# A change to a kernel

A Trainium2 kernel in raw Bass. Each change is traced through the code before it is run; then its result is given, and at the end why.

## The inputs

From the reference program:

~~~python
D_MODEL = 1024
BATCH = 1
SEQ = 1024
DEPTH = 1
HEAD_DIM = 64
D_MIX = D_MODEL
SSM_GROUP = 16
SSM_WIDTH = D_MIX // 4
SSM_GROUPS = SSM_WIDTH // SSM_GROUP
SSM_STATE = 64
DSA_HEADS = (D_MIX - SSM_WIDTH) // (2 * HEAD_DIM)
FOX_HEADS = DSA_HEADS
DSA_WIDTH = DSA_HEADS * HEAD_DIM
FOX_WIDTH = FOX_HEADS * HEAD_DIM
DSA_PATTERNS = ((128, 1), (512, 4), (2048, 16))
DSA_BLOCK = 128
FOX_BLOCK = 128
D_FF = ((8 * D_MODEL // 3 + 255) // 256) * 256
IN_SIZES = (SSM_WIDTH, 3 * DSA_WIDTH, 3 * FOX_WIDTH, FOX_HEADS)
N_IN = sum(IN_SIZES)
RMS_EPS = 1e-6
kernel_name = 'hybrid_s5_dilated_fox_block'
_drawn_inputs = setup_inputs
def setup_inputs(seed: int = 0) -> dict:
    key = jax.random.key(seed)
    ks = jax.random.split(key, 24)
    f32 = jnp.float32
    L, D, G, P, C = DEPTH, D_MODEL, SSM_GROUPS, SSM_STATE, SSM_GROUP
    def nrm(k, shape, scale):
        return jax.random.normal(k, shape, f32) * scale
    def gain(k, shape):
        return 1.0 + 0.02 * jax.random.normal(k, shape, f32)
    n_idx = jnp.arange(P, dtype=f32)
    return {
        'x': jax.random.normal(ks[0], (BATCH, SEQ, D), f32),
        'g_pre_mix': gain(ks[1], (L, D)),
        'w_in': nrm(ks[2], (L, D, N_IN), D ** -0.5),
        'b_f': 1.0 + 3.0 * jax.random.uniform(ks[3], (L, FOX_HEADS), f32),
        'ssm_log_dt': jax.random.uniform(ks[4], (L, G), f32, math.log(1e-3), math.log(1e-1)),
        'ssm_a_re': -0.5 + 0.01 * jax.random.normal(ks[5], (L, G, P), f32),
        'ssm_a_im': math.pi * n_idx + 0.01 * jax.random.normal(ks[6], (L, G, P), f32),
        'ssm_b_re': nrm(ks[7], (L, G, P, C), (2 * C) ** -0.5),
        'ssm_b_im': nrm(ks[8], (L, G, P, C), (2 * C) ** -0.5),
        'ssm_c_re': nrm(ks[9], (L, G, C, P), (2 * P) ** -0.5),
        'ssm_c_im': nrm(ks[10], (L, G, C, P), (2 * P) ** -0.5),
        'ssm_d': nrm(ks[11], (L, SSM_WIDTH), 1.0),
        'w_glu': nrm(ks[12], (L, SSM_WIDTH, SSM_WIDTH), SSM_WIDTH ** -0.5),
        'b_glu': nrm(ks[13], (L, SSM_WIDTH), 0.01),
        'g_mix': gain(ks[14], (L, D_MIX)),
        'w_out': nrm(ks[15], (L, D_MIX, D), D_MIX ** -0.5),
        'g_post_mix': gain(ks[16], (L, D)),
        'g_pre_ffn': gain(ks[17], (L, D)),
        'w_gate_up': nrm(ks[18], (L, D, 2 * D_FF), D ** -0.5),
        'w_down': nrm(ks[19], (L, D_FF, D), D_FF ** -0.5),
        'g_post_ffn': gain(ks[20], (L, D)),
    }
def setup_inputs(seed=0):
    import zlib
    import numpy as np
    out = dict(_drawn_inputs(seed))
    spreads = {}
    factors = {'ssm_a_re': 8.0,
     'ssm_b_re': 3.358,
     'ssm_b_im': 3.402,
     'ssm_c_re': 3.332,
     'ssm_c_im': 3.374,
     'b_glu': 8.0,
     'g_mix': 3.541,
     'g_post_mix': 3.493,
     'g_pre_ffn': 3.466,
     'g_post_ffn': 5.126}
    for name, (base, spread) in spreads.items():
        noise = np.random.default_rng([zlib.crc32(name.encode()), seed]).standard_normal(out[name].shape)
        drawn = base * np.exp(spread * noise) if base else spread * noise
        out[name] = __import__('jax').numpy.asarray(drawn.astype(out[name].dtype))
    for name, factor in factors.items():
        out[name] = (out[name] * factor).astype(out[name].dtype)
    return out
~~~

## The kernel

This version passes the check below. Parts that the changes do not touch are left out, as marked.

~~~python
import math
from contextlib import ExitStack
import numpy as np
import concourse.bass as bass
from concourse import mybir
P = 128
D = 1024
SEQ = 1024
KT = D // P
NT = SEQ // P
HALF = 512
DH = 64
NH = 6
SSM_W = 256
G, CH, ST = 16, 16, 64
TS = 8
NC = SEQ // TS
NJ = G // 2
ATT_W = NH * DH
D_FF = 2816
FT = D_FF // P
KH = FT // 2
NCONV = 3
NPAIR = FT - NCONV
OPERANDS = ("A11", "S2", "A12", "S3", "S1", "A22", "S4")
SUMS = ("S1", "S2", "S3", "S4")
A_KEPT = ("A11", "A12", "A22", "S2", "S3", "S4", "S1")
B_KEPT = ("T1", "T3", "T4", "T2")
DOWN = (("A11", "B11"), ("S2", "T2"), ("S3", "T3"), ("S1", "T1"), ("A22", "T4"), ("S4", "B22"), ("A12", "B21"))
STEPS = len(DOWN) * KH
RAWS, SLOTS = 5, 12
VW = 256
VF = VW + NH
NV = 2 * ATT_W // VW
EPS = 1e-6
MASKED = -1e30
QB = 2
UNITS = NT // QB
ORDER = (3, 0, 2, 1)
PLACE = tuple(ORDER.index(g) for g in range(UNITS))
LNC_W = SEQ - P + QB * P
PCS = UNITS * (UNITS + 1) // 2
PR_W = P * NT * (NT + 1) // 2
def before(**steps):
    out, total = {}, 0
    for name, n in steps.items():
# ... lines 47 to 56 stand in the diff
class NormSemaphores:
    def __init__(self, sem, name):
        self.sums = sem(name + "_sums")
        self.mean = sem(name + "_mean")
        self.seed = sem(name + "_seed")
        self.rstd = sem(name + "_rstd")
class TileNormSemaphores:
    def __init__(self, sem, name):
        self.sums = sem(name + "_sums")
        self.mean = sem(name + "_mean")
        self.seed = sem(name + "_seed")
def block_kernel(nc, x_t, x_tok, gains, gain_rows, w_u, w_f, w_v, w_stream, w_out, w_down, s_par, s_bc, rows,
                 w_glu, b_f, lnc_dram, out_t):
    f32, f32r, bf16 = mybir.dt.float32, mybir.dt.float32r, mybir.dt.bfloat16
    ALU, ACT, AX = mybir.AluOpType, mybir.ActivationFunctionType, mybir.AxisListType
    ctx = ExitStack()
    with ctx:
        qk_dram = nc.dram_tensor("qk_scratch", (2, 4, NH // 2, P, SEQ), f32, kind="Internal").ap()
        v_dram = nc.dram_tensor("v_scratch", (2 * NH, P, NT, DH), f32, kind="Internal").ap()
        cum_dram = nc.dram_tensor("cum_scratch", (NH, SEQ), f32, kind="Internal").ap()
        hid_dram = nc.dram_tensor("hid_scratch", (len(A_KEPT), KH, P, HALF), f32, kind="Internal").ap()
        wd_dram = nc.dram_tensor("wd_scratch", (len(B_KEPT), KH, P, HALF), f32, kind="Internal").ap()
        first_dram = nc.dram_tensor("first_scratch", (P, 2, SEQ), f32, kind="Internal").ap()
        r_dram = nc.dram_tensor("r_scratch", (SEQ,), f32, kind="Internal").ap()
        x2_dram = nc.dram_tensor("x2_scratch", (P, NT, D), f32, kind="Internal").ap()
        qk_heads = qk_dram.rearrange("x a c (b d) n -> x a (c b) d n", b=2)
        def sem(name):
            return ctx.enter_context(nc.semaphore(name))
        def sem_list(name, n):
            return [sem(f"{name}{i}") for i in range(n)]
# ... lines 87 to 99 left out
        v_in, v_high_done, v_split, v_mm, v_scaled, v_out = (sem(n) for n in (
            "v_in", "v_high_done", "v_split", "v_mm", "v_scaled", "v_out"))
        f_mm, f_act, f_dve, cum_out = (sem(n) for n in ("f_mm", "f_act", "f_dve", "cum_out"))
        qk_high, qk_low, qk_out = sem("qk_high"), sem("qk_low"), sem_list("qk_out", 2)
        par_act, par_dve, powers, tz_in = (sem(n) for n in ("par_act", "par_dve", "powers", "tz_in"))
        s5_pe, s5_act, s5_dve, s5_pool = (sem(n) for n in ("s5_pe", "s5_act", "s5_dve", "s5_pool"))
# ... lines 106 to 159 left out
        r2 = region("hidden_region", 64 * KB,
                    [("uh", [P, KT, SSM_W], f32r), ("ul", [P, KT, SSM_W], f32r), ("u_raw", [P, KT, SSM_W], f32),
                     ("skip_acc", [P, SEQ], f32), ("vh", [P, 2, KT, VF], f32r), ("vl", [P, 2, KT, VF], f32r)],
                    [("dre", [P, NJ, TS + 1, CH], f32), ("dim", [P, NJ, TS + 1, CH], f32),
                     ("ere", [P, NJ, NC], f32), ("eim", [P, NJ, NC], f32), ("pt", [P, 2, NJ, (TS + 1) * CH], f32),
                     ("ut", [P, G, NC], f32),
                     ("tz", [P, G, P], f32), ("mt", [P, 2, NJ, P], f32), ("mb", [P, 2, NJ, P], f32),
# ... lines 167 to 182 left out
        dre, dim_, ere, eim, ut, tz, mt, mb, pt, wg, row = (r2[n] for n in
            ("dre", "dim", "ere", "eim", "ut", "tz", "mt", "mb", "pt", "wg", "row"))
# ... lines 185 to 187 left out
        r3 = region("sum_region", 32 * KB,
                    [("xt", [P, KT, SEQ], f32)],
                    [("vst", [P, NV, NT, VW], f32)],
                    [("hs", [P, 2, NJ, NC], f32), ("qk_hi", [P, 2, SEQ], f32r), ("qko", [P, 2, SEQ], f32),
                     ("yn", [P, TS, SSM_W], f32)],
# ... lines 193 to 201 left out
        xt, vst, hs, qk_hi, qk_lo, qko, yn, fz, ya, xr, xu, t1_hi, t1_lo, t4_hi, t4_lo, z = (r3[n] for n in
            ("xt", "vst", "hs", "qk_hi", "qk_lo", "qko", "yn", "fz", "ya", "xr", "xu", "t1_hi", "t1_lo", "t4_hi", "t4_lo",
             "z"))
        t1_raw, t4_raw = r3["t1_raw"], r3["t4_raw"]
        r4 = region("chunk_region", 24 * KB + 4 * TS * (SSM_W + NH) + 64,
                    [("w_hi", [P, 2, KT, P], f32r), ("w_lo", [P, 2, KT, P], f32r), ("w_raw", [P, 2, KT, P], f32),
                     ("ug", [P, G, TS, CH], f32), ("fl", [P, NT, NH], f32)],
# ... lines 209 to 221 left out
        ident = sb("ident", [P, P])
        ident2 = sb("ident2", [P, DH])
        ident_b = sb("ident_b", [P, P], bf16)
        mask_b = sb("mask_b", [P, P], bf16)
        ones = sb("ones", [P, P])
        sp = sb("sp", [P, 24, NJ])
        bc = sb("bc", [P, 4, NJ, CH])
        bbar = sb("bbar", [P, 2, NJ, CH])
        tb = sb("tb", [P, 2, NJ, CH])
        pw = sb("pw", [P, 2, TS + 1, NJ])
        pw_back = sb("pw_back", [P, 2, TS, NJ])
        warm = sb("warm", [P, 16])
        rn = sb("rn", [P, 4, 2 * NT])
        nm = sb("nm", [P, UNITS, QB])
        den = sb("den", [P, UNITS, QB])
        rden = sb("rden", [P, 2, QB])
        wp = sb("wp", [P, 2, 8, NJ])
        ssy = sb("ssy", [P, 4, 3 * NT])
        zs = sb("zs", [P, 3, NT, 6])
        bfs = sb("bfs", [NH, 1])
        f_raw = sb("f_raw", [P, KT, NH])
        ps = ctx.enter_context(nc.psum_tensor("ps", [P, 8, HALF], f32))
        (LDT, AR, AI, DT, ARDT, TH, DEC, RHO, KR, RR, SN, SH, CS, ABR, ABI, M1, MAG, CR, CI, TA, TB_, T1, T2,
         TC) = range(24)
        def q(n):
            return sp[:, n, :]
        GAIN_PRE, GAIN_MIX = range(2)
        ss = mb
        op_hi_c = op_hi[:].rearrange("p k (c t) -> p k t c", t=TS)
# ... lines 251 to 257 stand in the diff
        ssy_flat = ssy[:].rearrange("p a n -> p (a n)")
        v_raw = w_raw[:].rearrange("p s k n -> p (s k n)").rearrange("p (k n) -> p k n", n=VW)
        def half(h):
            return slice(h * HALF, (h + 1) * HALF)
        def token_rows(m):
            return xq[:, m, :] if m < 4 else xt[:, m - 4, :]
        def rows_at(m):
            return (xq_in[m], 16) if m < 4 else (x_in[m - 4], 32)
        SSM_MIX = [(k, h) for k in range(SSM_W // P) for h in range(2)]
        ATT_MIX = ((2, 6, 4), (6, 8, 5))
        def tok(m):
            return slice(m * P, (m + 1) * P)
        SSM_BANK = (2, 3, 6, 7)
        EARLY = 2
        def ssm_bank(n):
            return ps[:, SSM_BANK[n], :].rearrange("p (t c) -> p t c", t=4)
        def h_block(k, h):
            return [(x[:, 4 * k:4 * k + 4, half(h)]) for x in (op_hi, ol)]
        B11, B12, B21, B22 = h_block(0, 0), h_block(0, 1), h_block(1, 0), h_block(1, 1)
        MOVING = {"A11": B11, "S2": (t2_hi, t2_lo), "A12": B21, "S3": (t3_hi, t3_lo), "S1": (t1_hi, t1_lo),
                  "A22": (t4_hi, t4_lo), "S4": B22}
        def raw_block(name, b):
            gate, up = (raw_b[:, 0], raw_b[:, 1]) if b else (raw_a[:], raw_a_up[:])
            chunk = gate if name[1] == "1" else up
            k = 4 * (int(name[2]) - 1)
            return chunk[:, k:k + 4, :]
        def sum_of(name, n):
            if isinstance(n, int) and n == 0:
                return s_tmp[:, OPERANDS.index(name)]
            return s_sum[:, SUMS.index(name)]
# ... lines 288 to 291 left out
        def pairs(e, step):
            for n in range(2):
                step(n, n)
            with e.Fori(1, (NPAIR - 1) // 2) as i:
# ... lines 296 to 323 left out
        def steps(e, lo, hi, step, peel=0):
            for c in range(lo, lo + peel):
                step(c, c // 2, c % 2, c - lo)
            if hi > lo + peel:
                with e.Fori(0, (hi - lo - peel) // 2) as i:
# ... lines 329 to 334 left out
        def split_high(e, c, m, j):
# ... lines 336 to 338 left out
            e.activation(w_hi[:, j, :, :], w_raw[:, j, :, :], ACT.Copy).then_inc(w_high, 1)
# ... lines 340 to 346 left out
        def ffn_high(e, c, m, j):
            e.wait_ge(mm_done, c * 2 - 2)
            e.wait_ge(w_loaded[j], m * 16 + 16)
            e.activation(w2_hi[:, j, :, :], w2_raw[:, j, :, :], ACT.Copy).then_inc(w_high, 1)
# ... lines 351 to 356 left out
        def chunk_products(e, c, j, x_hi, x_lo, nk=KT, before=None, late=0):
            e.wait_ge(w_split, c + 1)
            for h in range(2):
# ... lines 360 to 362 left out
                for k in range(nk):
                    if before:
                        before(h, k)
# ... lines 366 to 380 left out
        def rsqrt_out(e, link, norm, y, v, t, count=1):
# ... lines 382 to 404 left out
        def _(sync):
# ... lines 406 to 411 left out
            sync.dma_start(bc[:], s_bc).then_inc(bc_in, 16)
            sync.dma_start(bfs[:], b_f).then_inc(bc_in, 16)
            sync.dma_start(f_raw[:], w_f).then_inc(bc_in, 16)
            for w in range(NV):
# ... lines 416 to 430 left out
            sync.wait_ge(v_split, NV)
            for j in range(2):
                load_chunk(sync, j, 0, j, w_stream[j])
            for w in range(NV):
                sync.wait_ge(v_scaled, NT * (w + 1))
                for h in range(4):
                    sync.dma_start(v_dram[4 * w + h], vst[:, w, :, h * DH:(h + 1) * DH]).then_inc(v_out, 16)
# ... lines 438 to 445 left out
            for part in range(NH // 2 - 1):
                with sync.Fori(0, 2) as i:
# ... lines 448 to 473 left out
            with sync.Fori(1, NH - 2) as i:
# ... lines 475 to 527 left out
            def load_pair(n, b):
# ... lines 529 to 538 left out
                for i, out in enumerate((raw_b[:, 0], raw_b[:, 1]) if b else (raw_a[:], raw_a_up[:])):
# ... lines 540 to 581 left out
            with sync.Fori(1, (NPAIR - 2) // 2) as i:
# ... lines 583 to 586 left out
            for s in range(RAWS + 4, STEPS):
                load_step(s)
                if s == 2 * KH:
# ... lines 590 to 592 left out
                    for h in (1, 0):
                        ms = slice(h * NT // 2, (h + 1) * NT // 2)
                        sync.dma_start(x2r[:, ms, :], x2_dram[:, ms, :]).then_inc(x2_again[h], 16)
            for n, m in enumerate(LAST_TILES):
# ... lines 597 to 602 left out
        def group_at(a, b):
            return 2 * (4 * (a % 2) + b) + a // 2
# ... lines 605 to 619 left out
        def bodies(e, step):
            def body(i, first, last):
                for n, (j, g) in enumerate(BODY):
# ... lines 623 to 626 left out
            with e.Fori(1, NH - 1) as i:
# ... lines 628 to 646 left out
        def _(act):
            act.preload_act_table_set("natural_log_exp_and_others")
            act.wait_ge(gains_in, 16)
            for k in range(KT):
                act.wait_ge(x_in[k], 16)
                act.activation(op_hi[:, k, :], xt[:, k, :], ACT.Copy,
                               scale=g_sb[:, GAIN_PRE, k:k + 1]).then_inc(x_high, 1)
                if k % 2 == 0:
                    act.wait_ge(uf_in[k // 2], 16)
                    act.activation(uh[:, k:k + 2, :], u_raw[:, k:k + 2, :], ACT.Copy).then_inc(uf_high, 1)
# ... lines 657 to 663 left out
            def v_high(w):
# ... lines 665 to 667 left out
                act.activation(vh[:, w % 2, :, 0:VW], v_raw, ACT.Copy).then_inc(v_high_done, 1)
            act.wait_ge(bc_in, 16 * 3)
            act.activation(vh[:, 0, :, VW:VF], f_raw[:], ACT.Copy)
# ... lines 671 to 677 left out
            for k in range(SSM_W // P):
                for h in range(2):
                    act.activation(ud[:, k, half(h)], ps[:, 2 * k + h, :], ACT.Copy).then_inc(uf_copied, 1)
# ... lines 681 to 683 left out
            for b in range(TS // 2):
                act.wait_ge(ud_mm, b + 1)
                act.activation(ug[:, :, 2 * b:2 * b + 2, :].rearrange("p g t c -> p t g c"),
                               ps[:, b, :].rearrange("p (t g c) -> p t g c", t=2, c=CH), ACT.Copy).then_inc(uf_copied, 1)
            act.wait_ge(n1s_norm.rstd, 1)
            act.wait_ge(x_split, KT)
            for w in range(NV):
                if w + 1 < NV:
                    v_high(w + 1)
                for m in range(NT):
                    if w == NV - 1 and m == 4:
                        split_high(act, 0, 0, 0)
                    act.wait_ge(v_mm, NT * w + m + 1)
                    if w == 0:
                        act.activation(fl[:, m, :], ps[:, 4 + m % 4, VW:VF], ACT.Copy, scale=rn[:, 0, m:m + 1])
                    act.activation(vst[:, w, m, :], ps[:, 4 + m % 4, 0:VW], ACT.Copy,
                                   scale=rn[:, 0, m:m + 1]).then_inc(v_scaled, 1)
            act.wait_ge(f_dve, 1)
            act.preload_act_table_set("natural_log_exp_and_others")
            act.activation(fz[:, 1, :], fz[:, 1, :], ACT.Exp).then_inc(f_act, 1)
            act.wait_ge(f_act, 1)
            act.activation(fz[:, 1, :], fz[:, 1, :], ACT.Ln, bias=ones[0:NH, 0:1]).then_inc(f_act, 1)
            for a in range(4):
                act.wait_ge(s5_pe, S5_PE["ut_mm"] + a + 1)
                ins = act.activation(ut[:, 4 * a:4 * a + 4, :], quarter(a), ACT.Copy)
            ins.then_inc(s5_act, 1)
            def qk_high_parts(c, j):
                act.wait_ge(evacuated, c * 2 + 2)
                if due(c - 1):
                    act.wait_ge(qk_out[j], c * 16 - (16 * j))
                act.activation(qk_hi[:, j, :], qko[:, j, :], ACT.Copy).then_inc(qk_high, 1)
            def next_split(c, m, j, n):
                ahead(split_high, act, c, m, j)
            def qk_step(c, m, j, n):
                ahead(split_high, act, c, m, j)
                if due(c):
                    qk_high_parts(c - 1, 1 - j)
            steps(act, 0, 4, qk_step, peel=4)
            for a in range(4):
# ... lines 723 to 732 stand in the diff
            act.activation(yn[:], yn[:], ACT.Gelu_apprx_tanh).then_inc(s5_act, 1)
            steps(act, 8, 10, qk_step, peel=2)
            for a in range(4):
                act.wait_ge(s5_pe, S5_PE["gt_mm"] + a + 1)
                ins = act.activation(gt[:, 4 * a:4 * a + 4, :], quarter(a), ACT.Copy)
            ins.then_inc(s5_act, 1)
            act.wait_ge(s5_dve, S5_DVE["glu_sum"] + 1)
            act.activation(sg[:], sg[:], ACT.Sigmoid).then_inc(s5_act, 1)
            steps(act, 10, 11, qk_step, peel=1)
            act.wait_ge(s5_dve, S5_DVE["y_gated"] + 1)
            for t in range(TS):
                ins = act.activation(sg[:, t, :], yn[:, t, :], ACT.Square, accum_out=ssy[:, 0, t:t + 1])
            ins.then_inc(s5_act, 1)
            act.wait_ge(v_out, 16 * 4 * NV)
            act.wait_ge(s5_act, S5_ACT["y_ssm_sq"] + 1)
            act.dma_start(lnc[:], lnc_dram).then_inc(lnc_in, 16)
            act.dma_start(vv[:, 0, :, :], v_dram[0]).then_inc(values_in[0], 16)
            rsqrt_act(act, nm_norm, ssy[:, 2, 0:NT], ssy[:, 1, 0:NT])
            qk_high_parts(10, 0)
            qk_high_parts(11, 1)
            def exp_row(i, j, g, r):
                u = unit(i, j, g)
                if due(piece(i, j, g, 0) - (PCS - g - 1)):
                    act.wait_ge(pt_mm, piece(i, j, g, 0) - (PCS - g - 1))
                if due(u - 3):
                    act.wait_ge(y_done, u - 3)
                act.wait_ge(row_max_done, u * 2 + (r + 1))
                act.activation(probs(g, r), score_banks(r)[:, 0:width(g, r)], ACT.Exp, scale=-1.0,
                               bias=nm[:, g, r:r + 1], accum_out=den[:, g, r:r + 1]).then_inc(exp_done, 1)
            def pt_high(i, j, g, b):
# ... lines 763 to 766 left out
                act.activation(kept(pth[:, slot % 4, :], g, b), kept(ps[:, 4 + slot % 2, :], g, b),
                               ACT.Copy).then_inc(pt_high_done, 1)
            def ot_copy(i, j, g):
# ... lines 770 to 772 left out
                act.activation(ot[:, PLACE[g] % 2, :], outputs_bank(g), ACT.Copy).then_inc(ot_done, 1)
# ... lines 774 to 789 left out
            def ssm_high(n):
                k, h = SSM_MIX[n]
                act.wait_ge(mix_mm, n + 1)
                act.activation(op_hi_c[:, k, 4 * h:4 * h + 4, :], ssm_bank(n), ACT.Copy,
                               scale=g_sb[:, GAIN_MIX, k:k + 1]).then_inc(mix_high, 1)
            def att_high(m):
                for n, (lo, hi, bank) in enumerate(ATT_MIX):
                    act.wait_ge(mix_mm, len(SSM_MIX) + 2 * m + n + 1)
                    act.activation(op_hi[:, lo:hi, tok(m)], att_bank(lo, hi, bank), ACT.Copy).then_inc(mix_high, 1)
            def z_squares(m):
                act.wait_ge(z_mm, m + 1)
                for n in range(2):
                    ins = act.activation(junk[:, half(n)], ps[:, 2 * (m % 2) + n, :], ACT.Square, accum_out=stat(0, m, n))
                ins.then_inc(zo_norm.sums, 1)
            def x2_squares(m):
                act.wait_ge(x2_done, m + 1)
                for n in range(2):
                    ins = act.activation(junk[:, half(n)], xu[:, half(n)], ACT.Square, accum_out=stat(1, m, n))
                ins.then_inc(h2_norm.sums, 1)
            def h2_high_part(m):
                for q in range(2):
                    act.wait_ge(ht_mm, 2 * m + q + 1)
                    act.activation(op_hi[:, 4 * q:4 * q + 4, tok(m)], h2_bank(q), ACT.Copy).then_inc(h2_high, 1)
# ... lines 813 to 845 left out
            def operand_high(name, n, b):
# ... lines 847 to 855 left out
                act.activation(s_hi[:, j], operand(name, n, b), ACT.Copy).then_inc(s_high, 1)
            def t_high_part(t_hi, t_raw, n):
                act.wait_ge(t_diff, n + 1)
                act.activation(t_hi[:], t_raw[:], ACT.Copy).then_inc(t_high, 1)
# ... lines 860 to 875 left out
            def down_high(s):
# ... lines 877 to 885 left out
                act.activation(slot_at(s, "hi"), raw_at(s), ACT.Copy).then_inc(dn_high, 1)
            def act_strassen(n, b):
# ... lines 888 to 893 left out
                act.activation(ev[:, 0], product_bank("A11"), ACT.Copy).then_inc(s_act, 1)
# ... lines 895 to 933 left out
        def _(dve):
            chain = [0]
            def link(ins):
                chain[0] += 1
                ins.then_inc(dve_chain, 1)
                dve.wait_ge(dve_chain, chain[0])
# ... lines 940 to 985 left out
            def input_matrix():
                dve.wait_ge(bc_in, 16 * 3)
                cr = q(CR).unsqueeze(2).to_broadcast((P, NJ, CH))
                ci = q(CI).unsqueeze(2).to_broadcast((P, NJ, CH))
                cmul(bbar[:, 0], bbar[:, 1], cr, ci, bc[:, 0], bc[:, 1], tb[:, 0], tb[:, 1])
                dve.tensor_scalar(tb[:, 0], bc[:, 2], -1.0, None, ALU.mult)
                dve.tensor_scalar(tb[:, 1], bc[:, 3], -1.0, None, ALU.mult)
            def abar_powers():
# ... lines 994 to 998 left out
                while n < TS:
                    hi = slice(n + 1, 2 * n + 1)
                    lo = slice(1, n + 1)
                    a_re, a_im = (pw[:, r, lo, :] for r in range(2))
                    b_re, b_im = (pw[:, r, n:n + 1, :].to_broadcast((P, n, NJ)) for r in range(2))
                    t1 = ssy_flat[:, 0:n * NJ].rearrange("p (l j) -> p l j", j=NJ)
                    t2 = ssy_flat[:, TS // 2 * NJ:TS // 2 * NJ + n * NJ].rearrange("p (l j) -> p l j", j=NJ)
# ... lines 1006 to 1009 left out
            def chunk_rotations():
# ... lines 1011 to 1014 left out
                for dst in squarings:
                    cmul(q(T1), q(T2), wp[:, 0, src], wp[:, 1, src], wp[:, 0, src], wp[:, 1, src], q(TA), q(TB_))
                    dve.tensor_copy(wp[:, 0, dst, :], q(T1))
                    link(dve.tensor_copy(wp[:, 1, dst, :], q(T2)))
                    src = dst
                dve.tensor_copy(q(TC), q(T1)).then_inc(powers, 1)
# ... lines 1021 to 1051 left out
            tt(ug[:], ug[:], rs.unsqueeze(1).unsqueeze(3).to_broadcast((P, G, TS, CH)),
# ... lines 1053 to 1060 left out
            shape = (P, NJ, TS, CH)
            a_re, a_im = (pw_back[:, r].rearrange("p l j -> p j l").unsqueeze(3).to_broadcast(shape) for r in range(2))
            b_re, b_im = (bbar[:, r].unsqueeze(2).to_broadcast(shape) for r in range(2))
            m_re, m_im = (mt[:, r].rearrange("p j (s c) -> p j s c", s=TS) for r in range(2))
            u1, u2 = (hs[:, r].rearrange("p j (s c) -> p j s c", s=TS) for r in range(2))
# ... lines 1066 to 1077 left out
            dve.wait_ge(v_out, 16 * 4 * NV)
            dve.wait_ge(v_mm, NV * NT)
            tt(u1, a_re, b_re, ALU.mult)
            link(tt(u2, a_im, b_im, ALU.mult))
            link(tt(m_re, u1, u2, ALU.subtract))
            evacuate_qk(0, 0, 0)
            ahead(split_low, dve, 1, 0, 1)
            tt(u1, a_re, b_im, ALU.mult)
            link(tt(u2, a_im, b_re, ALU.mult))
            tt(m_im, u1, u2, ALU.add).then_inc(s5_dve, 1)
            evacuate_qk(1, 0, 1)
            qk_step(2, 1, 0, 2)
            dve.wait_ge(f_act, 2)
            link(dve.tensor_scalar(fz[:, 0, :], fz[:, 0, :], 0.0, None, ALU.min))
            link(tt(fz[:, 1, :], fz[:, 1, :], fz[:, 0, :], ALU.subtract))
            dve.tensor_tensor_scan(out=fz[:, 0, :], data0=ones[0:NH, 0:1].to_broadcast((NH, SEQ)), data1=fz[:, 1, :],
                                   initial=0.0, op0=ALU.mult, op1=ALU.add).then_inc(f_dve, 1)
            qk_step(3, 1, 1, 3)
            ahead(split_low, dve, 4, 2, 0)
            dve.wait_ge(s5_pe, S5_PE["x_mm"] + 1)
            dve.wait_ge(s5_pool, S5_POOL["e_done"] + 1)
            x_re, x_im = (ps[:, 4 + 2 * r:6 + 2 * r, :].rearrange("p b (j c) -> p (b j) c", c=NC) for r in range(2))
            t1, t2 = (pt[:, r, :, 0:NC] for r in range(2))
            z_re, z_im = mt[:, 0], mt[:, 1]
            tt(t1, x_re, ere[:], ALU.mult)
            link(tt(t2, x_im, eim[:], ALU.mult))
            link(tt(z_re, t1, t2, ALU.add))
            tt(t1, x_im, ere[:], ALU.mult)
            link(tt(t2, x_re, eim[:], ALU.mult))
            link(tt(z_im, t1, t2, ALU.subtract))
            for r in range(2):
                for j in range(NJ):
# ... lines 1110 to 1118 stand in the diff
                 ere[:, :, cut], eim[:, :, cut], t1[:, :, cut], t2[:, :, cut])
            dve.tensor_copy(q(TC), q(T1)).then_inc(s5_dve, 1)
            evacuate_qk(5, 2, 1)
            steps(dve, 6, 8, qk_step)
            dve.wait_ge(s5_pe, S5_PE["y_mm"] + 1)
            dve.wait_ge(s5_pool, S5_POOL["du_done"] + 1)
            for g in range(G):
                a, b = bank_of(g)
                y = ps[:, 4 + a, b * P:(b + 1) * P].rearrange("p (t o) -> p t o", t=TS)
                ins = tt(yn[:, :, g * CH:(g + 1) * CH], y, ug[:, g], ALU.add)
            ins.then_inc(s5_dve, 1)
            steps(dve, 8, 10, qk_step, peel=2)
            dve.wait_ge(s5_pe, S5_PE["glu_mm"] + 1)
            tt(sg[:], ps[:, 4:8, :].rearrange("p b (t n) -> p (b t) n", t=2),
               row[:, 1:2, :].to_broadcast((P, TS, SSM_W)), ALU.add).then_inc(s5_dve, 1)
            dve.wait_ge(s5_act, S5_ACT["glu_sig"] + 1)
            tt(yn[:], yn[:], sg[:], ALU.mult).then_inc(s5_dve, 1)
            qk_step(10, 5, 0, 10)
            dve.wait_ge(s5_act, S5_ACT["y_ssm_sq"] + 1)
            rsqrt_in(dve, nm_norm, ssy[:, 1, 0:NT], ssy[:, 0, 0:NT], SSM_W)
            rsqrt_out(dve, link, nm_norm, ssy[:, 2, 0:NT], ssy[:, 1, 0:NT], ssy[:, 3, 0:NT])
            dve.wait_ge(nm_norm.rstd, 1)
            tt(yn[:], yn[:], ssy[:, 2, 0:NT].unsqueeze(2).to_broadcast((P, TS, SSM_W)),
               ALU.mult).then_inc(att_ready, 1)
            dve.memset(ql[DH:P].bitcast(f32), 0.0).then_inc(att_ready, 1)
            evacuate_qk(11, 5, 1)
            def values_high(i, j):
                hc = i * 2 + j
                if due(hc * PCS - PCS):
                    dve.wait_ge(pv_done, hc * PCS - PCS)
# ... lines 1149 to 1211 left out
            last_squares(slice(NT // 2, NT), 2 * NH * UNITS - 1)
            y_unit(NH - 1, *BODY[-1])
            link(last_squares(slice(0, NT // 2), 2 * NH * UNITS))
# ... lines 1215 to 1224 left out
            def tile_scale(m):
                for a in range(2):
                    part = slice(a * ATT_W, (a + 1) * ATT_W)
                    ins = dve.scalar_tensor_tensor(out=ya_flat[:, m, part], in0=ya_flat[:, m, part],
                                                   scalar=ssy[:, 2, NT * (a + 1) + m:NT * (a + 1) + m + 1],
                                                   in1=mix_row[:, part], op0=ALU.mult, op1=ALU.mult)
                ins.then_inc(tile_scaled, 1)
            def att_low(m):
                for n, (lo, hi, bank) in enumerate(ATT_MIX):
# ... lines 1234 to 1313 left out
            def combine(n):
                even, odd = hf, hf_odd
                a11, a21, a12, a22 = even[:, half(0)], even[:, half(1)], odd[:, half(0)], odd[:, half(1)]
# ... lines 1317 to 1389 left out
            def put(p, m):
# ... lines 1391 to 1397 left out
                for out, other in PUT[p]:
                    if other is None:
                        ins = dve.tensor_copy(quad(out, m), bank)
                    else:
                        ins = tt(quad(out, m), bank, quad(other, m), ALU.add)
                    ins.then_inc(dn_out, 1)
# ... lines 1404 to 1430 left out
        def _(pool):
            chain = [0]
            def link(ins):
                chain[0] += 1
                ins.then_inc(pool_chain, 1)
                pool.wait_ge(pool_chain, chain[0])
# ... lines 1437 to 1453 left out
            shape = (P, NJ, TS + 1, CH)
            p_re, p_im = (pw[:, r].rearrange("p l j -> p j l") for r in range(2))
            t1, t2 = (pt[:, r].rearrange("p j (l o) -> p j l o", o=CH) for r in range(2))
            for l_ in range(TS + 1):
                pr_ = p_re[:, :, l_:l_ + 1].to_broadcast((P, NJ, CH))
                pi_ = p_im[:, :, l_:l_ + 1].to_broadcast((P, NJ, CH))
                tt(t1[:, :, l_], bc[:, 2], pr_, ALU.mult)
                tt(t2[:, :, l_], bc[:, 3], pi_, ALU.mult)
            link(pool.memset(ere[:, :, 0:1], 1.0))
            link(tt(dre[:].rearrange("p j l o -> p (j l o)"), pt[:, 0].rearrange("p j n -> p (j n)"),
                    pt[:, 1].rearrange("p j n -> p (j n)"), ALU.subtract))
            for l_ in range(TS + 1):
                pr_ = p_re[:, :, l_:l_ + 1].to_broadcast((P, NJ, CH))
                pi_ = p_im[:, :, l_:l_ + 1].to_broadcast((P, NJ, CH))
                tt(t1[:, :, l_], tb[:, 0], pi_, ALU.mult)
                tt(t2[:, :, l_], tb[:, 1], pr_, ALU.mult)
            link(pool.memset(eim[:, :, 0:1], 0.0))
            link(tt(dim_[:].rearrange("p j l o -> p (j l o)"), pt[:, 0].rearrange("p j n -> p (j n)"),
                    pt[:, 1].rearrange("p j n -> p (j n)"), ALU.add))
            pool.memset(pt[:, 0, 0:1, 0:1], 0.0).then_inc(s5_pool, 1)
            pool.wait_ge(s5_pool, S5_POOL["d_done"] + 1)
            for b in range(7):
                n = 1 << b
                lo, hi = slice(0, n), slice(n, 2 * n)
                w_re, w_im = (wp[:, r, b, :].unsqueeze(2).to_broadcast((P, NJ, n)) for r in range(2))
                s1, s2 = (pt[:, r, :, 0:n] for r in range(2))
                s3, s4 = (pt[:, r, :, 64:64 + n] for r in range(2))
                tt(s1, ere[:, :, lo], w_re, ALU.mult)
                tt(s2, eim[:, :, lo], w_im, ALU.mult)
                tt(s3, ere[:, :, lo], w_im, ALU.mult)
                link(tt(s4, eim[:, :, lo], w_re, ALU.mult))
                tt(ere[:, :, hi], s1, s2, ALU.subtract)
                link(tt(eim[:, :, hi], s3, s4, ALU.add))
            pool.memset(pt[:, 0, 0:1, 0:1], 0.0).then_inc(s5_pool, 1)
            pool.wait_ge(v_mm, NV * NT)
            pool.dma_start(wg[:], w_glu).then_inc(row_in, 16)
            pool.dma_start(row[:], rows.partition_broadcast(P)).then_inc(row_in, 16)
            pool.memset(tz[:], 0.0).then_inc(s5_pool, 1)
            pool.wait_ge(row_in, 32)
            pool.wait_ge(s5_act, S5_ACT["ut_out"] + 1)
# ... lines 1494 to 1499 stand in the diff
            for c in range(2):
                qk_low_parts(c, c % 2)
            pool.wait_ge(f_dve, 2)
            pool.dma_start(cum_dram, fz[:, 0, :]).then_inc(cum_out, 16)
            qk_low_parts(2, 0)
# ... lines 1505 to 1512 stand in the diff
            def head_squares(i, j):
                hc = i * 2 + j
                pool.wait_ge(y_done, hc * UNITS + UNITS)
                if due(hc * 2):
                    pool.wait_ge(y_att_sq, hc * 2)
                pool.wait_ge(gains_in, 16)
                y = ya[:, :, i + NH * j, :]
                tt(y_sq[:, j], y, y, ALU.mult).then_inc(y_att_sq, 1)
                pool.wait_ge(y_att_sq, hc * 2 + 1)
                tt(y_sq_sum[:, j], y_sq_sum[:, j], y_sq[:, j], ALU.add).then_inc(y_att_sq, 1)
            def stage(i, j):
                hc = i * 2 + j
                if due(hc * NT - NT):
                    pool.wait_ge(qk_done, hc * NT - NT)
                for out, part, kind in ((qa[0:DH], 0, 0), (qa[DH:P], 0, 0), (ks[0:DH], 0, 1), (ks[DH:P], 1, 1),
                                        (ql[0:DH], 1, 0)):
                    pool.dma_start(out[:, j, :], qk_heads[part, 2 * j + kind, i]).then_inc(staged[j], 16)
            def out_weights(k, i):
                pool.wait_ge(wo_in, i * 16)
                pool.sem_inc(pool_waited, 1)
                pool.tensor_copy(wo_hi[:, k, :], wo_raw[:, k, :]).then_inc(wo_split, 1)
                pool.wait_ge(wo_split, k * 2 + 1)
                pool.sem_inc(pool_waited, 1)
                tt(wo_lo[:, k, :], wo_raw[:, k, :], wo_hi[:, k, :].bitcast(f32), ALU.subtract).then_inc(wo_split, 1)
            def restore(out, block, n):
                tt(out[:], block[0].bitcast(f32), block[1].bitcast(f32), ALU.add).then_inc(t_back, 1)
            def weight_sums(n, b):
                if isinstance(n, int) and n == 0:
                    pool.wait_ge(z_mm, NT)
# ... lines 1542 to 1595 left out
            for j in range(2):
                stage(0, j)
                qk_low_parts(10 + j, j)
# ... lines 1599 to 1605 left out
            with pool.Fori(1, NH - 1) as i:
# ... lines 1607 to 1619 left out
            for n, (out, block_) in enumerate(((t1_raw, B12), (t3_raw, B22), (t2_raw, B11), (t4_raw, B21))):
# ... lines 1621 to 1626 left out
            with pool.Fori(1, KH // 2 + 1) as i:
# ... lines 1628 to 1635 left out
            with pool.Fori(KH // 2 + 2, (NPAIR - 1) // 2) as i:
# ... lines 1637 to 1641 left out
        def _(pe):
            pe.wait_ge(x_high, 1)
            pe.wait_ge(uf_high, 1)
            U_TILES = [(n, slice(n * P, (n + 1) * P)) for n in range(SSM_W // P)]
# ... lines 1646 to 1668 left out
            for w in range(NV):
# ... lines 1670 to 1673 left out
                    if due(NT * w + m - 3):
                        pe.wait_ge(v_scaled, NT * w + m - 3)
                    n = VW if w else VF
                    out = ps[:, 4 + m % 4, 0:n]
                    for k in range(KT):
                        pe.matmul(out, op_hi[:, k, tok(m)], vh[:, w % 2, k, 0:n], start=k == 0, stop=False)
                        pe.matmul(out, op_hi[:, k, tok(m)], vl[:, w % 2, k, 0:n], start=False, stop=False)
                        last = pe.matmul(out, op_lo[:, k, tok(m)], vh[:, w % 2, k, 0:n], start=False, stop=k == KT - 1)
                    last.then_inc(v_mm, 1)
            pe.wait_ge(ident_set, 1)
            pe.wait_ge(uf_scaled, 1)
            pe.wait_ge(v_scaled, NT)
            for m in range(NT):
                last = pe.transpose(ps[0:NH, 2 + m // 4, (m % 4) * P:(m % 4 + 1) * P], fl[:, m, :], ident[:])
            last.then_inc(f_mm, 1)
            pe.wait_ge(v_scaled, NV * NT)
            for a in range(4):
                for b in range(4):
                    g = 4 * a + b
                    last = pe.transpose(ps[:, 4 + a, b * P:(b + 1) * P],
                                        ug[:, g, :, :].rearrange("p t c -> p (t c)"), ident[:])
                last.then_inc(s5_pe, 1)
            pe.wait_ge(f_dve, 1)
            def qk_step(c, m, j, n):
                chunk_products(pe, c, j, op_hi, op_lo)
            steps(pe, 0, 4, qk_step, peel=4)
            pe.wait_ge(s5_dve, S5_DVE["mt_done"] + 1)
            pe.wait_ge(s5_act, S5_ACT["ut_out"] + 1)
            for a in range(4):
                for b in range(4):
# ... lines 1704 to 1717 stand in the diff
                for g in range(G):
                    j, rows_ = g // 2, slice(ST * (g % 2), ST * (g % 2 + 1))
                    last = pe.matmul(ps[rows_, 4 + 2 * r + j // 4, (j % 4) * NC:(j % 4 + 1) * NC],
                                     mb[:, r, j, rows_], ut[:, g, :], start=True, stop=True)
# ... lines 1722 to 1739 stand in the diff
            pe.wait_ge(s5_act, S5_ACT["gelu_done"] + 1)
            for a in range(4):
                for b in range(4):
                    t, k = (4 * a + b) // 2, (4 * a + b) % 2
                    last = pe.transpose(ps[:, 4 + a, b * P:(b + 1) * P], yn[:, t, k * P:(k + 1) * P], ident[:])
                last.then_inc(s5_pe, 1)
            pe.wait_ge(s5_act, S5_ACT["gt_out"] + 1)
            pe.wait_ge(row_in, 32)
            for t in range(TS):
                for k in range(2):
                    last = pe.matmul(ps[:, 4 + t // 2, (t % 2) * SSM_W:(t % 2 + 1) * SSM_W], gt[:, 2 * t + k, :],
                                     wg[:, k, :], start=k == 0, stop=k == 1)
            last.then_inc(s5_pe, 1)
            steps(pe, 10, 12, qk_step)
            pe.wait_ge(s5_dve, S5_DVE["glu_sum"] + 1)
            pe.wait_ge(evacuated, 2 * C_FFN)
            def scores(i, j, g, r):
                u, w = unit(i, j, g), width(g, r)
                if g == ORDER[0] and r == 0:
                    pe.wait_ge(staged[j], i * 80 + 80)
                if due(u * 2 + (r - 1)):
                    pe.wait_ge(exp_done, u * 2 + (r - 1))
                qs = slice((QB * g + r) * P, (QB * g + r + 1) * P)
                for b in range(-(-w // HALF)):
                    n = min(HALF, w - b * HALF)
                    out, key = ps[:, 2 * r + b, 0:n], slice(b * HALF, b * HALF + n)
                    masked = j == 1 and b == (w - 1) // HALF
                    pe.matmul(out, qa[:, j, qs], ks[:, j, key], start=True, stop=False)
                    last = pe.matmul(out, ql[:, j, qs], ks[:, j, key], start=False, stop=not masked)
                    if masked:
# ... lines 1770 to 1772 left out
            def transposed(i, j, g, b):
# ... lines 1774 to 1778 left out
                for n, (a, r) in enumerate(parts_of(g, b)):
# ... lines 1780 to 1782 left out
            def outputs(i, j, g, b):
# ... lines 1784 to 1790 left out
                for a in range(2):
                    rows_ = [r for a_, r in parts_of(g, b) if a_ == a]
                    out = outputs_bank(g)[:, rows_[0] * P:QB * P]
                    cols = slice(a * QB * P, (a * QB + len(rows_)) * P)
# ... lines 1795 to 1820 left out
            def ssm_transposed(n):
                k, h = SSM_MIX[n]
                for a in range(4):
                    last = pe.transpose(ps[:, SSM_BANK[n], a * P:(a + 1) * P], yn[:, 4 * h + a, k * P:(k + 1) * P], ident[:])
# ... lines 1825 to 1843 left out
            def token_products(m, between):
# ... lines 1845 to 1848 left out
                for n, k in enumerate(order):
# ... lines 1850 to 1872 left out
            def tile_products(c, j, h, f, before=None):
# ... lines 1874 to 1877 left out
                for k in range(KT):
                    if before:
                        before(k)
# ... lines 1881 to 1889 left out
            def pe_strassen(n, b):
                for j, name in enumerate(OPERANDS):
# ... lines 1892 to 1933 left out
            tile_products(C_FFN, 0, 0, 0, before=lambda k: h2_transposed(NT - 2) if k == KT // 2 else None)
# ... lines 1935 to 1952 left out
def layout(x, g_pre_mix, w_in, b_f, ssm_log_dt, ssm_a_re, ssm_a_im, ssm_b_re, ssm_b_im, ssm_c_re, ssm_c_im,
# ... lines 1954 to 1967 left out
    states = lambda a: a[0].reshape(NJ, 2 * ST).T
    by_state = lambda a: a[0].reshape(NJ, 2 * ST, CH).transpose(1, 0, 2)
    log_dt = np.repeat(ssm_log_dt[0][:, None], ST, axis=1)[None]
# ... lines 1971 to 2003 left out
~~~

## The check

Each version is built for the chip and then run in the instruction-level simulator with its race detector on. The run must end, and the outputs must be finite and agree with the reference within bounds. A version can fail by a data race, a semaphore race, a deadlock, NaN or inf, wrong values, a read of memory that it has not written, or a refusal by the build. The simulator fills memory that was never written with NaN and refuses most reads of bytes that still belong to an earlier tile.

## Change 1, to the kernel above

~~~diff
--- before.py
+++ after.py
@@ -47,10 +47,10 @@
         out[name] = total
         total += n
     return out
-S5_PE = before(ut_mm=4, mb_mm=4, kl_mm=4, x_mm=1, y_mm=1, gt_mm=4, glu_mm=1)
+S5_PE = before(ut_mm=4, mb_mm=4, kl_mm=2, x_mm=1, y_mm=1, gt_mm=4, glu_mm=1)
 S5_ACT = before(ut_out=1, mb_out=1, kl_out=1, gelu_done=1, gt_out=1, glu_sig=1, y_ssm_sq=1)
-S5_DVE = before(mt_done=1, h_done=1, y_sum=1, glu_sum=1, y_gated=1)
-S5_POOL = before(d_done=1, e_done=1, tz_zero=1, du_done=1)
+S5_DVE = before(mt_done=1, z_read=1, h_done=1, y_sum=1, glu_sum=1, y_gated=1)
+S5_POOL = before(d_done=1, e_done=1, tz_zero=1, du_done=1, b_pair=1, d_halves=1)
 C_QK = 0
 C_FFN = C_QK + 4 * NH // 2
 C_CONV = C_FFN + 2 * NCONV
@@ -251,7 +251,9 @@
         ud_c = ud[:].rearrange("p k (c t) -> p k t c", t=TS)
         ol_c = ol[:].rearrange("p k (c t) -> p k t c", t=TS)
         junk = bc[:].rearrange("p a j c -> p (a j c)").bitcast(bf16)
+        b_pair = bc[:].rearrange("p (r q) j o -> p r (q j o)", r=2).rearrange("p r (j h o) -> p r j h o", j=NJ, h=2)
         kl = hs[:].rearrange("p r j c -> p (r j) c")
+        d_odd = mt
         gt = mt[:].rearrange("p r j c -> p (r j) c")
         sg = mb[:].rearrange("p r j c -> p (r j c)").rearrange("p (t n) -> p t n", t=TS)
         ya_flat = ya[:].rearrange("p m h d -> p m (h d)")
@@ -723,10 +725,10 @@
                 act.wait_ge(s5_pe, S5_PE["mb_mm"] + a + 1)
                 ins = act.activation(mb[:, a // 2, 4 * (a % 2):4 * (a % 2) + 4, :], quarter(a), ACT.Copy)
             ins.then_inc(s5_act, 1)
-            for a in range(4):
+            for a in range(2):
                 act.wait_ge(s5_pe, S5_PE["kl_mm"] + a + 1)
-                ins = act.activation(kl[0:CH, group_at(a, 0):group_at(a, 3) + 1:2, :],
-                                     ps[0:CH, 4 + a, :].rearrange("p (g c) -> p g c", g=4), ACT.Copy)
+                ins = act.activation(kl[0:2 * CH, 4 * a:4 * a + 4, :],
+                                     ps[0:2 * CH, 4 + a, :].rearrange("p (g c) -> p g c", g=4), ACT.Copy)
             ins.then_inc(s5_act, 1)
             steps(act, 4, 8, qk_step, peel=2)
             act.wait_ge(s5_dve, S5_DVE["y_sum"] + 1)
@@ -1110,9 +1112,10 @@
                     ins = dve.tensor_tensor_scan(out=ss[:, r, j, :], data0=sp[:, RHO, j:j + 1].to_broadcast((P, NC)),
                                                  data1=mt[:, r, j, :], initial=0.0, op0=ALU.mult, op1=ALU.add)
             link(ins)
+            dve.tensor_copy(q(TC), q(T1)).then_inc(s5_dve, 1)
             evacuate_qk(4, 2, 0)
             ahead(split_low, dve, 5, 2, 1)
-            dve.wait_ge(tz_in, 16 * TS)
+            dve.wait_ge(tz_in, 32 * TS)
             dve.memset(hs[:, :, :, 0:1], 0.0)
             cut = slice(0, NC - 1)
             cmul(hs[:, 0, :, 1:NC], hs[:, 1, :, 1:NC], ss[:, 0, :, cut], ss[:, 1, :, cut],
@@ -1494,6 +1497,14 @@
             for t in range(TS):
                 ins = tt(ug[:, :, t, :], ug[:, :, t, :], row[:, 0, :].rearrange("p (g c) -> p g c", c=CH), ALU.mult)
             ins.then_inc(s5_pool, 1)
+            link(pool.memset(bc[:], 0.0))
+            for h in range(2):
+                rows_ = slice(ST * h, ST * (h + 1))
+                ins = pool.tensor_copy(b_pair[rows_, :, :, h, :], bbar[rows_])
+                if h == 0:
+                    link(ins)
+            ins.then_inc(s5_pool, 1)
+            pool.wait_ge(s5_pool, S5_POOL["b_pair"] + 1)
             def qk_low_parts(c, j):
                 pool.wait_ge(qk_high, c + 1)
                 tt(qk_lo[:, j, :], qko[:, j, :], qk_hi[:, j, :].bitcast(f32), ALU.subtract).then_inc(qk_low, 1)
@@ -1505,8 +1516,22 @@
             pool.wait_ge(s5_act, S5_ACT["kl_out"] + 1)
             pool.wait_ge(s5_pool, S5_POOL["tz_zero"] + 1)
             for s in range(TS):
-                pool.dma_start(tz[CH * s:CH * (s + 1), :, CH * s:P], kl[0:CH, :, 0:P - CH * s]).then_inc(tz_in, 16)
-            with pool.Fori(0, 3) as i:
+                for h in range(2):
+                    pool.dma_start(tz[CH * s:CH * (s + 1), h:G:2, CH * s:P],
+                                   kl[CH * h:CH * (h + 1), 0:NJ, 0:P - CH * s]).then_inc(tz_in, 16)
+            for j in range(2):
+                qk_low_parts(3 + j, 1 - j)
+            even, odd = slice(0, ST), slice(ST, P)
+            pool.wait_ge(s5_dve, S5_DVE["z_read"] + 1)
+            link(pool.memset(d_odd[even], 0.0))
+            for r, d in enumerate((dre, dim_)):
+                link(pool.tensor_copy(d_odd[odd, r], d[odd, :, 1:TS + 1, :].rearrange("p j l o -> p j (l o)")))
+                ins = pool.memset(d[odd], 0.0)
+                if r == 0:
+                    link(ins)
+            ins.then_inc(s5_pool, 1)
+            pool.wait_ge(s5_pool, S5_POOL["d_halves"] + 1)
+            with pool.Fori(1, 3) as i:
                 for j in range(2):
                     qk_low_parts(i * 2 + (3 + j), 1 - j)
             qk_low_parts(9, 1)
@@ -1704,14 +1729,13 @@
                     last = pe.transpose(ps[:, 4 + a, b * P:(b + 1) * P], mt[:, a // 2, 4 * (a % 2) + b, :], ident[:])
                 last.then_inc(s5_pe, 1)
             pe.wait_ge(s5_act, S5_ACT["mb_out"] + 1)
-            pe.wait_ge(s5_pool, S5_POOL["d_done"] + 1)
-            for a in range(4):
+            pe.wait_ge(s5_pool, S5_POOL["b_pair"] + 1)
+            for a in range(2):
                 for b in range(4):
-                    g = group_at(a, b)
-                    r, j = slice(ST * (g % 2), ST * (g % 2 + 1)), g // 2
-                    out = ps[0:CH, 4 + a, b * P:(b + 1) * P]
-                    pe.matmul(out, bbar[r, 0, j, :], dre[r, j, 0:TS, :], start=True, stop=False)
-                    last = pe.matmul(out, bbar[r, 1, j, :], dim_[r, j, 0:TS, :], start=False, stop=True)
+                    j = 4 * a + b
+                    out = ps[0:2 * CH, 4 + a, b * P:(b + 1) * P]
+                    pe.matmul(out, b_pair[:, 0, j], dre[:, j, 0:TS, :], start=True, stop=False)
+                    last = pe.matmul(out, b_pair[:, 1, j], dim_[:, j, 0:TS, :], start=False, stop=True)
                 last.then_inc(s5_pe, 1)
             pe.wait_ge(s5_act, S5_ACT["kl_out"] + 1)
             for r in range(2):
@@ -1722,18 +1746,20 @@
             last.then_inc(s5_pe, 1)
             steps(pe, 4, 8, qk_step)
             pe.wait_ge(s5_dve, S5_DVE["h_done"] + 1)
-            pe.wait_ge(tz_in, 16 * TS)
+            pe.wait_ge(tz_in, 32 * TS)
             def y_out(g):
                 a, b = bank_of(g)
                 return ps[:, 4 + a, b * P:(b + 1) * P]
             for g in range(G):
                 pe.matmul(y_out(g), ut[:, g, :], tz[:, g, :], start=bank_of(g)[1] == 0, stop=False)
+            pe.wait_ge(s5_pool, S5_POOL["d_halves"] + 1)
             for half_ in range(2):
-                r = slice(ST * half_, ST * (half_ + 1))
                 for j in range(NJ):
                     out = y_out(2 * j + half_)
-                    pe.matmul(out, hs[r, 0, j, :], dre[r, j, 1:TS + 1, :], start=False, stop=False)
-                    last = pe.matmul(out, hs[r, 1, j, :], dim_[r, j, 1:TS + 1, :], start=False,
+                    d_re, d_im = ((d_odd[:, r, j, :] for r in range(2)) if half_ else
+                                  (d[:, j, 1:TS + 1, :] for d in (dre, dim_)))
+                    pe.matmul(out, hs[:, 0, j, :], d_re, start=False, stop=False)
+                    last = pe.matmul(out, hs[:, 1, j, :], d_im, start=False,
                                      stop=bank_of(2 * j + half_)[1] == 3)
             last.then_inc(s5_pe, 1)
             steps(pe, 8, 10, qk_step)
~~~

### Trace

1. Hunks in the diff's order.
   - Count tables: `kl_mm` 4 to 2; `z_read` enters `S5_DVE` at 1; `b_pair` and `d_halves` enter `S5_POOL` at 4 and 5.
   - Views: `b_pair` on `bc`, `d_odd` on `mt`.
   - Act: the `kl` copy, two banks (4, 5), 32 partitions.
   - DVE: a new increment after the scans; the `tz_in` wait becomes 32·8 = 256.
   - Pool: fills `b_pair`; 16 `tz` DMAs instead of 8; first trip of the qk loop peeled; fills `d_odd` and zeroes the upper half of `dre`/`dim_`.
   - PE: `kl` products by pair; `y` products over all 128 rows.

2. View shape. `bc` is [128, 4, 8, 16], 512 floats per partition. `(r q)` with r=2 gives [2, 256], and `(j h o)` = 8·2·16 = 256. `b_pair[:, 0, j]` is [128, 2, 16], 32 contiguous floats. `b_pair[rows_, :, :, h, :]` is [64, 2, 8, 16], the shape of `bbar[rows_]`. The total size closes.

3. Is `bc` dead when Pool clears it? Its printed readers are DVE's `input_matrix` and Pool's products with `bc[:, 2]` and `bc[:, 3]`. Pool's own readers feed `dre` through `link`, so they are complete. DVE's last read of `bc` makes `tb[:, 1]`, which Pool consumes in `tt(t2[:, :, l_], tb[:, 1], pr_, ALU.mult)`; Pool must be ordered behind that write, and `bbar` is produced earlier on the same DVE queue. The Pool wait itself lies in left-out lines 1437 to 1453. The printed consumption of `tb` precedes the new code. The later `junk` use by Act comes after `z_mm`, far behind the PE reads.

4. Fill of `b_pair`. `link(pool.memset(bc[:], 0.0))` completes, then rows 0..63 go to h=0 and rows 64..127 to h=1, the first linked and the second incrementing `s5_pool`. Each copy stays on its own partitions, so the Trainium skill's GPSIMD page warning about Q7 cores reading one another's partitions is not met; the waits are there as well. Pool operands are all SBUF.

5. `s5_pool` counts. Issue order is d, e, tz memset, du, b_pair, d_halves: values 1 to 6. The table gives `b_pair` 4 and `d_halves` 5, so the waits are 5 and 6, each the full total of all increments so far. PE dropped `d_done + 1` = 1; waiting for 5 implies it. Pool's own wait for 5 stands before the sixth increment. DVE's waits for 2 and 4 can be met by no other set.

6. PE `kl`. For a=0, j=0..3 in bank 4; for a=1, j=4..7 in bank 5. Output rows 0..15 receive the sum over state rows 0..63 (group 2j), rows 16..31 that over rows 64..127 (group 2j+1), since the other block is zero. Each `start=True` clears bits of bank × quadrant 0, but the preceding column's pair has already ended, so nothing is lost. Could the two-dimensional stationary operand be refused? Its free dims have steps 16 and 1 and counts 2 and 16, one contiguous run of 32; the skill's description of operands as step/count pairs allows it. M=32, K=128, and the moving operand `dre[:, j, 0:TS, :]` keeps its former free shape.

7. Act `kl`. Waits use `kl_mm` + 1 and + 2; the destination `kl[0:32, 4a:4a+4, :]` is slots 0..7, hence `hs[:, 0]`. DVE's `u1`/`u2` use of `hs` ended at `mt_done`, which PE awaited before the transposes. PE issues `x_mm` into banks 4..7 only after `kl_out`, so Act's reads of 4 and 5 are over. PE's mb transposes were drained at `mb_out`.

8. `tz` DMAs. For s=0, h=0: `tz[0:16, 0:16:2, 0:128]` from `kl[0:16, 0:8, 0:128]`. For s=3, h=1: `tz[48:64, 1:16:2, 48:128]` from `kl[16:32, 0:8, 0:80]`. For s=7, h=1: 16 × 8 × 16 on both sides. Group 2j+h takes slot j, matching step 6. Sixteen DMAs at 16 give 256, and both waiters ask for the whole 256, so the warning on sharing one semaphore among DMAs is satisfied. DVE overwrites `hs` only after that total.

9. DVE `z_read`. `link(ins)` waits for the last of 16 scans, then a copy increments. Order on DVE is mt_done, z_read, h_done; the table says 0, 1, 2. Pool waits for 2, PE for 3. The scans read `mt` and write `ss = mb`; the later `cmul` reads `ss`, `ere`, `eim`, `t1`, `t2` and not `mt`. Thus `mt` is free at value 2.

10. Pool `d_odd`. Are there still readers of `dre`/`dim_`? The `kl` products are complete, because Pool waited `kl_out`. `d_odd[even]` is zeroed (both r); for r=0 the linked copy moves `dre[64:128, :, 1:9, :]` as [64, 8, 128] into `mt[64:128, 0]`, then the source half is zeroed; the same for `dim_`, whose copy is linked before its memset. Every byte of `d_odd` is thus written. PE waits 6 before any use.

11. PE `y`. Even: all 128 rows of `hs[:, 0, j, :]` against `dre` with upper rows zero. Odd: against `d_odd` with lower rows zero. `hs` is fully written: column 0 by the memset, 1..127 by `cmul`, so zero times a finite value. Generators are unpacked at once, so `j` and `r` are current. Starts and stops follow `bank_of` in the unchanged visiting order: g=0, 8, 1, 9 open banks 4..7, and the last product of each bank stops it. The sole new wait inside the open groups changes no bits. Later `gt = mt` is written by Act after PE's transposes, behind these reads.

12. Could the moved Pool work close a cycle? `qk_low_parts(3, 1)` and `(4, 0)` equal the old trip i=0; the loop 1..2 does c=5..8, then 9. Part 4 needs `qk_high` 5, from Act's step c=5, which needs `evacuated` 10 from `evacuate_qk(4, 2, 0)`; DVE issues that right after `z_read` and before the `tz_in` wait. The `tz` DMAs precede these Pool waits. The `d` work needs only `z_read`. PE reaches the `d_halves` wait after chunks 4..7; evacuating chunk 7 may need output 5, which needs Pool's part 5, issued after `d_halves`, which itself depends on no later chunk. No circle forms. For `b_pair`, Pool needs `v_mm`, `row_in` and `ut_out`, all earlier than PE's wait.

13. The riskiest access is zeroing `d[odd]` in place and reusing `mt`; `pool.wait_ge(s5_act, S5_ACT["kl_out"] + 1)`, the `z_read` wait and PE's `d_halves` wait close it. What remains uncertain is the unseen Pool wait behind step 3 and acceptance of the two-dimensional weight operand. No fault was found; the forecast is a pass.

Verdict before the run: it passes the check (chance of passing: 87 in 100).

### Result

The version passed the check. It also gave the right result on a Trainium2 chip.

## Why change 1 passed

A near version read memory that it had not written, or went out of bounds:

~~~text
RuntimeError: Attempt to read data for sbuf tensor fz (id: 93) accessed memory that's potentially conflicting with
  - yn (line 140, 
~~~

From that version to this one:

~~~diff
--- before.py
+++ after.py
@@ -252,5 +252,5 @@
         ol_c = ol[:].rearrange("p k (c t) -> p k t c", t=TS)
         junk = bc[:].rearrange("p a j c -> p (a j c)").bitcast(bf16)
-        b_pair = yn[:, 0:2, :].rearrange("p r (j h o) -> p r j h o", j=NJ, h=2)
+        b_pair = bc[:].rearrange("p (r q) j o -> p r (q j o)", r=2).rearrange("p r (j h o) -> p r j h o", j=NJ, h=2)
         kl = hs[:].rearrange("p r j c -> p (r j) c")
         d_odd = mt
@@ -1498,6 +1498,5 @@
                 ins = tt(ug[:, :, t, :], ug[:, :, t, :], row[:, 0, :].rearrange("p (g c) -> p g c", c=CH), ALU.mult)
             ins.then_inc(s5_pool, 1)
-            pool.wait_ge(v_out, 16 * 4 * NV)
-            link(pool.memset(yn[:, 0:2, :], 0.0))
+            link(pool.memset(bc[:], 0.0))
             for h in range(2):
                 rows_ = slice(ST * h, ST * (h + 1))
~~~

The likeliest break was the home of `b_pair`: Pool clears and fills it while the forget-gate chain is still running. `bc[:]` is its own allocation (`sb("bc", [P, 4, NJ, CH])`), outside the shared regions. Its printed early readers are `input_matrix` and Pool's products with `bc[:, 2]` and `bc[:, 3]`. They are finished before `link(pool.memset(bc[:], 0.0))`, given the Pool waits left out. PE then waits for `S5_POOL["b_pair"] + 1`.

The near version put `b_pair` in `yn[:, 0:2, :]`. Both `yn` and `fz` come from `sum_region`, and the message says a read of `fz` met bytes claimed by `yn`. Its `v_out` wait covered only the DMAs reading `vst`. Pool cleared `yn` before its own `pool.wait_ge(f_dve, 2)` and `pool.dma_start(cum_dram, fz[:, 0, :])`, so at least that later read of `fz` came after the overwrite. The message does not name the reader: it is likely this DMA or one of DVE's `fz` operations. Moving the view to `bc` removes the overlap.

The deciding rule is the check's: the simulator refuses most reads, under the old name, of bytes that another tensor has taken over and that still belong to it. It comes from the message. The later `junk` view of `bc` is used by Act after `z_mm`.

The trace in hindsight. The forecast was right. Step 3 decided it, by asking whether `bc` is dead when Pool clears it; it did not state that `bc` shares no region with a live buffer such as `fz`.

Step 4's reason is false in "Each copy stays on its own partitions, so" the warning "is not met": what the copies read is `bbar`, which DVE wrote. Cores are counted from the operand's start: the h=1 copy, starting at 64, uses cores 0 to 3 on rows that the memset, starting at 0, wrote with cores 4 to 7. The `link` on the memset orders them.

Step 3 rested on left-out Pool waits, step 11 on the unprinted `bank_of`, and step 12 on unprinted waits. The pass settles the doubts about the weight operand and a deadlock.

To carry over. When a change borrows a buffer for a new operand, list every tensor that shares its region and find the last read of each after the borrowing write, including DMAs issued later on the same queue.
